# Merging the weight-chunk completion semaphores into one count, and priming the scatter semaphores of the expert loop

A Trainium2 kernel in raw Bass, reviewed for correctness before it was run.

## The reference

~~~python
import jax, jax.numpy as jnp
from jax import lax
import numpy as np
D_MODEL = 1024
BATCH = 1
SEQ = 256
DEPTH = 1
GRID_W = 64
NA_HEADS = 8
NA_HEAD_DIM = 64
NA_ROWS = 8
NA_COLS = 16
SWA_Q_HEADS = 8
SWA_KV_HEADS = 2
SWA_HEAD_DIM = 64
SWA_WINDOW = 128
SWA_BLOCK = 128
ROPE_THETA = 10000.0
N_EXPERTS = 32
TOP_K = 4
D_FF_EXPERT = 1024
SWIGLU_LIMIT = 7.0
SWIGLU_ALPHA = 1.702
EXPERT_BLOCK = 256
RMS_EPS = 1e-5
NA_WIDTH = NA_HEADS * NA_HEAD_DIM
SWA_Q_WIDTH = SWA_Q_HEADS * SWA_HEAD_DIM
SWA_KV_WIDTH = SWA_KV_HEADS * SWA_HEAD_DIM
IN_SIZES = (NA_WIDTH, NA_WIDTH, NA_WIDTH, SWA_Q_WIDTH, SWA_KV_WIDTH, SWA_KV_WIDTH, D_MODEL, D_MODEL)
D_IN = sum(IN_SIZES)
IN_SPLITS = tuple(int(v) for v in np.cumsum(IN_SIZES)[:-1])
kernel_name = 'hybrid_natten_swa_moe_encoder'
def rmsnorm(x, g):
    xf = x.astype(jnp.float32)
    y = xf * lax.rsqrt(jnp.mean(xf * xf, axis=-1, keepdims=True) + RMS_EPS)
    return (y * g.astype(jnp.float32)).astype(x.dtype)
def rope(x, pos):
    half = x.shape[-1] // 2
    inv_freq = ROPE_THETA ** (-jnp.arange(half, dtype=jnp.float32) / half)
    ang = pos.astype(jnp.float32)[:, None] * inv_freq[None, :]
    cos = jnp.cos(ang)[None, :, None, :]
    sin = jnp.sin(ang)[None, :, None, :]
    xf = x.astype(jnp.float32)
    x1, x2 = xf[..., :half], xf[..., half:]
    return jnp.concatenate([x1 * cos - x2 * sin, x2 * cos + x1 * sin], axis=-1).astype(x.dtype)
def neighborhood_attention(q, k, v, rpb):
    b, s, h, dh = q.shape
    rows = s // GRID_W
    kr = min(NA_ROWS, rows)
    scale = dh ** -0.5
    qg = q.reshape(b, rows, GRID_W, h, dh)
    kg = k.reshape(b, rows, GRID_W, h, dh)
    vg = v.reshape(b, rows, GRID_W, h, dh)
    col = np.arange(GRID_W)
    cstart = np.clip(col - NA_COLS // 2, 0, GRID_W - NA_COLS)
    cidx = cstart[:, None] + np.arange(NA_COLS)[None, :]
    rpb_c = rpb[:, :, cidx - col[:, None] + NA_COLS - 1]
    def one_row(r):
        rs = jnp.clip(r - kr // 2, 0, rows - kr)
        kw = lax.dynamic_slice_in_dim(kg, rs, kr, axis=1)[:, :, cidx]
        vw = lax.dynamic_slice_in_dim(vg, rs, kr, axis=1)[:, :, cidx]
        qr = lax.dynamic_index_in_dim(qg, r, axis=1, keepdims=False)
        sc = jnp.einsum('bchd,bicjhd->bhcij', qr, kw).astype(jnp.float32) * scale
        dr = rs + jnp.arange(kr) - r + NA_ROWS - 1
        bias = jnp.take(rpb_c, dr, axis=1).transpose(0, 2, 1, 3)
        sc = sc + bias[None].astype(jnp.float32)
        p = jax.nn.softmax(sc.reshape(b, h, GRID_W, kr * NA_COLS), axis=-1)
        p = p.reshape(b, h, GRID_W, kr, NA_COLS).astype(v.dtype)
        return jnp.einsum('bhcij,bicjhd->bchd', p, vw)
    out = lax.map(one_row, jnp.arange(rows))
    return out.transpose(1, 0, 2, 3, 4).reshape(b, s, h * dh)
def sliding_window_gqa(q, k, v, sinks):
    b, s, hq, dh = q.shape
    hkv = k.shape[2]
    grp = hq // hkv
    nb = s // SWA_BLOCK
    scale = dh ** -0.5
    pad = ((0, 0), (SWA_BLOCK, SWA_BLOCK), (0, 0), (0, 0))
    kp = jnp.pad(k, pad).reshape(b, nb + 2, SWA_BLOCK, hkv, dh)
    vp = jnp.pad(v, pad).reshape(b, nb + 2, SWA_BLOCK, hkv, dh)
    kband = jnp.concatenate([kp[:, :-2], kp[:, 1:-1], kp[:, 2:]], axis=2)
    vband = jnp.concatenate([vp[:, :-2], vp[:, 1:-1], vp[:, 2:]], axis=2)
    qb = q.reshape(b, nb, SWA_BLOCK, hkv, grp, dh)
    sc = jnp.einsum('bnqkgd,bnjkd->bkgnqj', qb, kband).astype(jnp.float32) * scale
    qpos = jnp.arange(SWA_BLOCK)[:, None]
    koff = jnp.arange(3 * SWA_BLOCK)[None, :] - SWA_BLOCK
    rel_ok = jnp.abs(koff - qpos) <= SWA_WINDOW
    kabs = jnp.arange(nb)[:, None] * SWA_BLOCK + koff
    in_seq = (kabs >= 0) & (kabs < s)
    mask = rel_ok[None, :, :] & in_seq[:, None, :]
    sc = jnp.where(mask[None, None, None], sc, -jnp.inf)
    sink = sinks.astype(jnp.float32).reshape(1, hkv, grp, 1, 1, 1)
    m = jnp.maximum(jnp.max(sc, axis=-1, keepdims=True), sink)
    e = jnp.exp(sc - m)
    p = (e / (jnp.sum(e, axis=-1, keepdims=True) + jnp.exp(sink - m))).astype(v.dtype)
    o = jnp.einsum('bkgnqj,bnjkd->bnqkgd', p, vband)
    return o.reshape(b, s, hq * dh)
def moe_clamped_swiglu(h, w_router, b_router, w1, b1, w2, b2):
    b, s, d = h.shape
    t = b * s
    xt = h.reshape(t, d)
    logits = (xt @ w_router + b_router).astype(jnp.float32)
    top_v, top_i = lax.top_k(logits, TOP_K)
    gates = jax.nn.softmax(top_v, axis=-1)
    n_assign = t * TOP_K
    e_id = top_i.reshape(n_assign).astype(jnp.int32)
    tok = jnp.arange(n_assign, dtype=jnp.int32) // TOP_K
    wts = gates.reshape(n_assign)
    order = jnp.argsort(e_id, stable=True)
    e_sorted = e_id[order]
    counts = jnp.bincount(e_id, length=N_EXPERTS)
    start = jnp.cumsum(counts) - counts
    padded = (counts + EXPERT_BLOCK - 1) // EXPERT_BLOCK * EXPERT_BLOCK
    pend = jnp.cumsum(padded)
    pstart = pend - padded
    dest = pstart[e_sorted] + jnp.arange(n_assign, dtype=jnp.int32) - start[e_sorted]
    n_rows = n_assign + N_EXPERTS * EXPERT_BLOCK
    n_blk = n_rows // EXPERT_BLOCK
    row_tok = jnp.full((n_rows,), t, jnp.int32).at[dest].set(tok[order])
    row_w = jnp.zeros((n_rows,), jnp.float32).at[dest].set(wts[order])
    blk_exp = jnp.minimum(jnp.searchsorted(pend, jnp.arange(n_blk) * EXPERT_BLOCK, side='right'), N_EXPERTS - 1)
    x_ext = jnp.concatenate([xt, jnp.zeros((1, d), xt.dtype)], axis=0)
    def expert_block(args):
        rows, ex = args
        xb = x_ext[rows]
        gu = xb @ w1[ex] + b1[ex]
        gate = jnp.minimum(gu[:, :D_FF_EXPERT], SWIGLU_LIMIT)
        up = jnp.clip(gu[:, D_FF_EXPERT:], -SWIGLU_LIMIT, SWIGLU_LIMIT)
        glu = gate * jax.nn.sigmoid(gate * SWIGLU_ALPHA)
        return ((up + 1.0) * glu) @ w2[ex] + b2[ex]
    yb = lax.map(expert_block, (row_tok.reshape(n_blk, EXPERT_BLOCK), blk_exp))
    contrib = yb.reshape(n_rows, d).astype(jnp.float32) * row_w[:, None]
    y = jax.ops.segment_sum(contrib, row_tok, num_segments=t + 1)[:t]
    return y.reshape(b, s, d).astype(h.dtype)
def setup_inputs(seed: int = 0) -> dict:
    key = jax.random.key(seed)
    ks = jax.random.split(key, 18)
    f32 = jnp.float32
    def nrm(k, shape, scale):
        return jax.random.normal(k, shape, f32) * scale
    return {
        'x': nrm(ks[0], (BATCH, SEQ, D_MODEL), 1.0),
        'norm1_g': 1.0 + nrm(ks[1], (DEPTH, D_MODEL), 0.02),
        'w_in': nrm(ks[2], (DEPTH, D_MODEL, D_IN), D_MODEL ** -0.5),
        'b_in': nrm(ks[3], (DEPTH, D_IN), 0.02),
        'na_rpb': nrm(ks[4], (DEPTH, NA_HEADS, 2 * NA_ROWS - 1, 2 * NA_COLS - 1), 0.5),
        'swa_sinks': nrm(ks[5], (DEPTH, SWA_Q_HEADS), 1.0),
        'w_up_a': nrm(ks[6], (DEPTH, NA_WIDTH, D_MODEL), NA_WIDTH ** -0.5),
        'w_up_b': nrm(ks[7], (DEPTH, SWA_Q_WIDTH, D_MODEL), SWA_Q_WIDTH ** -0.5),
        'w_out': nrm(ks[8], (DEPTH, D_MODEL, D_MODEL), D_MODEL ** -0.5),
        'norm2_g': 1.0 + nrm(ks[9], (DEPTH, D_MODEL), 0.02),
        'w_router': nrm(ks[10], (DEPTH, D_MODEL, N_EXPERTS), D_MODEL ** -0.5),
        'b_router': nrm(ks[11], (DEPTH, N_EXPERTS), 0.01),
        'w1': nrm(ks[12], (DEPTH, N_EXPERTS, D_MODEL, 2 * D_FF_EXPERT), D_MODEL ** -0.5),
        'b1': nrm(ks[13], (DEPTH, N_EXPERTS, 2 * D_FF_EXPERT), 0.02),
        'w2': nrm(ks[14], (DEPTH, N_EXPERTS, D_FF_EXPERT, D_MODEL), D_FF_EXPERT ** -0.5),
        'b2': nrm(ks[15], (DEPTH, N_EXPERTS, D_MODEL), 0.02),
        'final_g': 1.0 + nrm(ks[16], (D_MODEL,), 0.02),
    }
def reference(x, norm1_g, w_in, b_in, na_rpb, swa_sinks, w_up_a, w_up_b, w_out,
              norm2_g, w_router, b_router, w1, b1, w2, b2, final_g):
    b, s, _ = x.shape
    pos = jnp.arange(s, dtype=jnp.int32)
    for l in range(DEPTH):
        h = rmsnorm(x, norm1_g[l])
        proj = h @ w_in[l] + b_in[l]
        qa, ka, va, qb, kb, vb, ga, gb = jnp.split(proj, IN_SPLITS, axis=-1)
        oa = neighborhood_attention(
            qa.reshape(b, s, NA_HEADS, NA_HEAD_DIM),
            ka.reshape(b, s, NA_HEADS, NA_HEAD_DIM),
            va.reshape(b, s, NA_HEADS, NA_HEAD_DIM),
            na_rpb[l])
        ob = sliding_window_gqa(
            rope(qb.reshape(b, s, SWA_Q_HEADS, SWA_HEAD_DIM), pos),
            rope(kb.reshape(b, s, SWA_KV_HEADS, SWA_HEAD_DIM), pos),
            vb.reshape(b, s, SWA_KV_HEADS, SWA_HEAD_DIM),
            swa_sinks[l])
        merged = jax.nn.sigmoid(ga) * (oa @ w_up_a[l]) + jax.nn.sigmoid(gb) * (ob @ w_up_b[l])
        x = x + merged @ w_out[l]
        h2 = rmsnorm(x, norm2_g[l])
        x = x + moe_clamped_swiglu(h2, w_router[l], b_router[l], w1[l], b1[l], w2[l], b2[l])
    return rmsnorm(x, final_g)
_drawn_inputs = setup_inputs
def setup_inputs(seed=0):
    import zlib
    import numpy as np
    out = dict(_drawn_inputs(seed))
    spreads = {}
    factors = {'swa_sinks': 64.0,
     'b1': 14.988,
     'b2': 17.365,
     'final_g': 23.39,
     'norm1_g': 3.84,
     'norm2_g': 4.646,
     'b_router': 5.13}
    for name, (base, spread) in spreads.items():
        noise = np.random.default_rng([zlib.crc32(name.encode()), seed]).standard_normal(out[name].shape)
        drawn = base * np.exp(spread * noise) if base else spread * noise
        out[name] = __import__('jax').numpy.asarray(drawn.astype(out[name].dtype))
    for name, factor in factors.items():
        out[name] = (out[name] * factor).astype(out[name].dtype)
    return out
~~~

## The kernel before

This version passed the check below.

Parts that the change does not touch are left out, as marked.

~~~python
from contextlib import ExitStack
import numpy as np
import concourse.bass as bass
from concourse import mybir
F32 = mybir.dt.float32
I32 = mybir.dt.int32
ALU = mybir.AluOpType
ACT = mybir.ActivationFunctionType
AX = mybir.AxisListType
P = 128
D = 1024
T = 256
MT = T // P
KD = D // P
GRID_W, ROWS, NA_ROWS, NA_COLS = 64, 4, 8, 16
HEADS, DH = 8, 64
NA_W = HEADS * DH
KV_HEADS = 2
WINDOW = 128
THETA = 10000.0
E, TOPK, FF = 32, 4, 1024
LIMIT, ALPHA, EPS = 7.0, 1.702, 1e-5
D_IN = 3 * NA_W + NA_W + 2 * KV_HEADS * DH + 2 * D
SCALE = DH ** -0.5
CW = 256
SLOT_F = 2048
SLOTS = 12
N_IN = D_IN // CW
N_UP = 4
N_OUT = D // CW
PRE = N_IN + N_UP + N_OUT
W1_CH, W2_CH = D // P, FF // (2 * P)
CAP = 64
OVER = 16
OVER_MAX = T * TOPK // (CAP + 1)
NBC = E + OVER
DR = 6
RPB_W = 2 * NA_COLS - 1
RPB = (2 * NA_ROWS - 1) * RPB_W
NEG = -1.0e30
FAR = 4096.0
_W = [("ident", P), ("rot", P), ("dup", 2 * P), ("dup_rot", 2 * P), ("cos", T), ("sin", T),
      ("na_mask", GRID_W), ("swa_mask", MT * T), ("before", P), ("slot", P), ("over", OVER), ("expert", 1)]
CONST = {}
# ... lines 45 to 48 left out
CONST_W = _at
# ... lines 50 to 90 left out
def build_block(nc, consts, x_in, norm1_g, w_in, b_in, na_rpb, swa_sinks, w_up_a, w_up_b, w_out,
                norm2_g, w_router, b_router, w1, b1, w2, b2, final_g, out):
    with ExitStack() as ctx:
        def sb(name, shape, dt=F32):
            return ctx.enter_context(nc.sbuf_tensor(name, shape, dt))
        def sem(name):
            return ctx.enter_context(nc.semaphore(name))
# ... lines 98 to 165 left out
        from_j = sb("from_j", [E, OVER])
        sel_off = sb("sel_off", [E, OVER])
        ctrl = sb("ctrl", [1, OVER + 1], I32)
        b1_pick = sb("b1_pick", [E, CAP])
        bank = ctx.enter_context(nc.psum_tensor("bank", [P, 8, 512], F32))
        quarter = lambda b: bank[:, b, :].rearrange("p (a t) -> p a t", t=P)
        half_ = lambda b: bank[:, b, :].rearrange("p (a t) -> p a t", t=T)
        x_landed, consts_landed, vec_landed = sem("x_landed"), sem("consts_landed"), sem("vec_landed")
        attn_small_landed, bias_landed = sem("attn_small_landed"), sem("bias_landed")
        final_g_landed = sem("final_g_landed")
        route_landed, expert_bias_landed = sem("route_landed"), sem("expert_bias_landed")
        landed = [sem(f"chunk_landed{n}") for n in range(SLOTS)]
        chunk_used = sem("chunk_used")
        dve_step = sem("dve_step")
        pool_step = sem("pool_step")
        ones_set, ssq_dve, ssq_act = sem("ones_set"), sem("ssq_dve"), sem("ssq_act")
        msq_ready, rstd_ready, h_ready = sem("msq_ready"), sem("rstd_ready"), sem("h_ready")
        hT_done, hT_ready = sem("hT_done"), sem("hT_ready")
        vec_done, vec_ready = sem("vec_done"), sem("vec_ready")
        proj_done, proj_read_dve, proj_read_act = sem("proj_done"), sem("proj_read_dve"), sem("proj_read_act")
        masked_bias, rope_done, rope_ready = sem("masked_bias"), sem("rope_done"), sem("rope_ready")
        scores_done, max_ready, exp_ready = sem("scores_done"), sem("max_ready"), sem("exp_ready")
        prob_ready, probT_done, probT_ready = sem("prob_ready"), sem("probT_done"), sem("probT_ready")
        o_done, o_ready, sig_ready = sem("o_done"), sem("o_ready"), sem("sig_ready")
        up_done, merged_ready, wo_done, x2_ready = sem("up_done"), sem("merged_ready"), sem("wo_done"), sem("x2_ready")
        h2_ready, h2T_done, h2T_ready = sem("h2_ready"), sem("h2T_done"), sem("h2T_ready")
        logT_done, logT_ready, log_done = sem("logT_done"), sem("logT_ready"), sem("log_done")
        top_ready, top_exp, chosen_ready, count_done = sem("top_ready"), sem("top_exp"), sem("chosen_ready"), sem("count_done")
        place_ready, extra_ready, start_done = sem("place_ready"), sem("extra_ready"), sem("start_done")
        tr_done, tr_ready, list_done, ctrl_ready = sem("tr_done"), sem("tr_ready"), sem("list_done"), sem("ctrl_ready")
        pick_ready, pick_g_ready, b1_pick_ready = sem("pick_ready"), sem("pick_g_ready"), sem("b1_pick_ready")
        xg_done, xg_ready, xgT_done, xgT_ready = sem("xg_done"), sem("xg_ready"), sem("xgT_done"), sem("xgT_ready")
        gate_ready, sigm_ready, hid_ready = sem("gate_ready"), sem("sigm_ready"), sem("hid_ready")
        hidT_done, hidT_ready = sem("hidT_done"), sem("hidT_ready")
        scatT_done, scatT_ready, down_ready, scatter_done = sem("scatT_done"), sem("scatT_ready"), sem("down_ready"), sem("scatter_done")
        y_done, out_ready, out_stored = sem("y_done"), sem("out_ready"), sem("out_stored")
        def C(name):
            return cst[:, CONST[name]]
        def slot_of(chunk):
            return chunk % SLOTS
        def landings(chunk):
            return 16 * (chunk // SLOTS + 1)
        def expert_slot(c):
            return slot_of(PRE + c), landings(PRE + c)
        BLK = W1_CH + W2_CH
        assert BLK == SLOTS and N_IN * CW == D_IN
        UNITS = HEADS
        FIRST_U = 6
        ROPE_U = 3
        GATE_C = 9
        BS, BT, BO, BK = 3, 5, 7, 2
        BG, BU, BX, BH = 4, 5, 6, 7
# ... lines 218 to 224 left out
        def _(sp):
# ... lines 226 to 229 left out
            def chunk_source(n):
                if n < N_IN:
                    return w_in[0, :, n * CW:(n + 1) * CW].rearrange("(k p) n -> p k n", p=P)
                n -= N_IN
                if n < N_UP:
                    w = (w_up_a, w_up_b)[n % 2]
                    return w[0, :, n // 2 * 512:(n // 2 + 1) * 512].rearrange("(k p) n -> p k n", p=P)
                n -= N_UP
                return w_out[0, :, n * CW:(n + 1) * CW].rearrange("(k p) n -> p k n", p=P)
            for n in range(PRE):
                if n >= SLOTS:
                    sp.wait_ge(chunk_used, n - SLOTS + 1)
                src = chunk_source(n)
                dst = ring[:, slot_of(n), :].rearrange("p (k n) -> p k n", n=src.shape[2])
# ... lines 244 to 263 left out
            def load_expert(e, blk):
                one = bass.ds(e, 1)
                for c in range(BLK):
                    sp.wait_ge(chunk_used, blk * BLK + PRE + c - SLOTS + 1)
                    s = expert_slot(c)[0]
                    if c < W1_CH:
# ... lines 270 to 308 left out
        def _(pe):
# ... lines 310 to 320 left out
            def project(c):
                if c >= 3:
                    if c - 3 < GATE_C:
                        pe.wait_ge(proj_read_dve, c - 2)
                    else:
                        pe.wait_ge(proj_read_act, c - 3 - GATE_C + 1)
                if c % 3 == BK and c > GATE_C:
                    pe.wait_ge(rope_ready, 1)
                w = ring[:, slot_of(c), :].rearrange("p (k n) -> p k n", n=CW)
                pe.wait_ge(landed[slot_of(c)], landings(c))
                dst = half_(c % 3)
                for a in range(2):
                    for k in range(KD):
                        st = dict(start=k == 0, stop=k == KD - 1)
                        if c in (4, 5):
                            last = pe.matmul(dst[:, a, :], hT[:, k, a * P:(a + 1) * P], w[:, k, :], **st)
                        elif c == 8 and a == 1:
                            continue
                        else:
                            last = pe.matmul(dst[:, a, :], w[:, k, a * P:(a + 1) * P], hT[:, k, :], **st)
                if c == 8:
                    for m in range(MT):
                        for k in range(KD):
                            last = pe.matmul(dst[:, 1, m * P:(m + 1) * P], hT[:, k, m * P:(m + 1) * P],
                                             w[:, k, P:2 * P], start=k == 0, stop=k == KD - 1)
                last.then_inc(proj_done, 1)
            def give_back(c):
                pe.wait_ge(proj_done, c + 1)
                pe.sem_inc(chunk_used, 1)
            def scores(u):
                pair = u % 4
                if u == 0:
                    pe.wait_ge(proj_read_dve, 4)
                if u == 4:
                    pe.wait_ge(rope_ready, 1)
                if u:
                    pe.wait_ge(max_ready, u)
                for qt in range(MT):
                    for i in range(2):
                        rows = slice(DH * i, DH * i + DH)
                        q, k = (qaT, kaT[:, pair, :]) if u < 4 else (qbT[:], kbT[:, pair // 2, :])
                        last = pe.matmul(bank[:, BS + i, qt * T:(qt + 1) * T], q[rows, pair, qt * P:(qt + 1) * P],
                                         k[rows, :], start=True, stop=True)
                last.then_inc(scores_done, 1)
            def attend(u):
                pair = u % 4
                pe.wait_ge(prob_ready, u + 1)
                if u == ROPE_U:
# ... lines 369 to 376 left out
                if u == 0:
                    pe.wait_ge(proj_read_dve, 6)
                if u:
                    pe.wait_ge(o_ready, u)
                for kt in range(2):
                    for i in range(2):
                        col = (2 * pair + i) * DH if u < 4 else NA_W + pair // 2 * DH
                        last = pe.matmul(bank[DH * i:DH * i + DH, BO, 0:T], v_sb[:, kt, col:col + DH],
                                         probT[:, i, kt, :], start=kt == 0, stop=kt == 1)
                last.then_inc(o_done, 1)
            def rotate():
                pe.wait_ge(proj_read_dve, 9)
                pe.wait_ge(o_ready, ROPE_U)
                for b in range(4):
                    pe.matmul(half_(BT + b // 2)[:, b % 2, :], C("rot"), qbT[:, b, :], start=True, stop=True)
                for g in range(KV_HEADS):
                    pe.matmul(half_(BO)[:, g, :], C("dup")[:, g * P:(g + 1) * P], kraw[:], start=True, stop=True)
                    last = pe.matmul(half_(BK)[:, g, :], C("dup_rot")[:, g * P:(g + 1) * P], kraw[:],
                                     start=True, stop=True)
                last.then_inc(rope_done, 1)
            for c in range(FIRST_U):
                project(c)
                give_back(c)
            for c in range(FIRST_U, N_IN):
                u = c - FIRST_U
                if u == ROPE_U:
                    rotate()
                if u < UNITS:
                    scores(u)
                project(c)
                give_back(c)
                if u < UNITS:
                    attend(u)
            pe.wait_ge(o_ready, UNITS)
            pe.wait_ge(proj_read_act, N_IN - GATE_C)
            for n in range(N_UP):
                c, branch = N_IN + n, n % 2
                w = ring[:, slot_of(c), :].rearrange("p (k n) -> p k n", n=512)
                pe.wait_ge(landed[slot_of(c)], landings(c))
                for j in range(4):
                    for k in range(4):
                        last = pe.matmul(half_(2 * n + j // 2)[:, j % 2, :], w[:, k, j * P:(j + 1) * P],
                                         oT[:, 4 * branch + k, :], start=k == 0, stop=k == 3)
                last.then_inc(up_done, 1)
                pe.wait_ge(up_done, n + 1)
                pe.sem_inc(chunk_used, 1)
            for n in range(N_OUT):
                c = N_IN + N_UP + n
                w = ring[:, slot_of(c), :].rearrange("p (k n) -> p k n", n=CW)
                pe.wait_ge(landed[slot_of(c)], landings(c))
                for m in range(MT):
                    for k in range(KD):
                        if k in (0, 4):
                            pe.wait_ge(merged_ready, k // 4 + 1)
                        last = pe.matmul(half_(n)[:, m, :], merged[:, k, m * P:(m + 1) * P], w[:, k, :],
                                         start=k == 0, stop=k == KD - 1)
                last.then_inc(wo_done, 1)
                pe.wait_ge(wo_done, n + 1)
                pe.sem_inc(chunk_used, 1)
            for m in range(MT):
                pe.wait_ge(h2_ready, m + 1)
                for a in range(2):
                    for j in range(4):
                        k = 4 * a + j
                        last = pe.transpose(quarter(4 + 2 * m + a)[:, j, :], h2[:, m, k * P:(k + 1) * P], C("ident"))
                    last.then_inc(h2T_done, 1)
            pe.wait_ge(h2T_ready, 2 * MT)
            pe.wait_ge(route_landed, 48)
            for k in range(KD):
                last = pe.matmul(bank[0:E, 4, 0:T], wr[:, k, :], h2T[:, k, :], start=k == 0, stop=k == KD - 1)
            last.then_inc(logT_done, 1)
            pe.wait_ge(x2_ready, N_OUT)
            for m in range(MT):
                for a in range(2):
                    pe.matmul(bank[:, 2 * m + a, :], C("ident"), x[:, m, a * 512:(a + 1) * 512],
                              start=True, stop=False, skip_group_check=True)
            pe.wait_ge(logT_ready, 1)
            for m in range(MT):
# ... lines 455 to 485 left out
            last.then_inc(tr_done, 1)
            pe.wait_ge(tr_ready, 2)
            over = is_exp[:, E:NBC]
            for m in range(MT):
                tok = slice(m * P, (m + 1) * P)
                pe.matmul(bank[:, 5, m * OVER:(m + 1) * OVER], placeT[:, tok], over, start=True, stop=False)
                pe.matmul(bank[:, 5, m * OVER:(m + 1) * OVER], ones[0:E, :], sel_off[:], start=False, stop=True)
                pe.matmul(bank[:, 5, (2 + m) * OVER:(3 + m) * OVER], shareT[:, tok], over, start=True, stop=True)
            pe.matmul(bank[0:1, 5, 4 * OVER:5 * OVER], C("expert")[0:E, :], over, start=True, stop=True)
            pe.matmul(bank[0:1, 5, 5 * OVER:5 * OVER + 1], extra[:, 0:1], ones[0:E, 0:1],
                      start=True, stop=True).then_inc(list_done, 1)
            pe.wait_ge(expert_bias_landed, 32)
            for m in range(MT):
                for a in range(2):
                    pe.matmul(bank[:, 2 * m + a, :], shareT[:, m * P:(m + 1) * P], b2_sb[:, a * 512:(a + 1) * 512],
                              start=False, stop=False, skip_group_check=True)
            def expert_block(b):
                pe.wait_ge(xgT_ready, b + 1)
                pe.wait_ge(b1_pick_ready, b + 1)
                pe.wait_ge(scatT_ready, b)
                parts = [(BG, 0), (BG, 1), (BU, 0), (BU, 1)]
                for q, (bk, a) in enumerate(parts):
                    pe.matmul(bank[CAP * a:CAP * (a + 1), bk, :], b1_pick[:], b1_sb[:, q * 512:(q + 1) * 512],
                              start=True, stop=False)
                for k in range(W1_CH):
                    s, count = expert_slot(k)
                    pe.wait_ge(landed[s], b * 16 + count)
                    kT = xgT[:, (k % 4) * P + k // 4 * CAP:(k % 4) * P + (k // 4 + 1) * CAP]
                    for q, (bk, a) in enumerate(parts):
                        last = pe.matmul(bank[CAP * a:CAP * (a + 1), bk, :], kT, ring[:, s, q * 512:(q + 1) * 512],
                                         start=False, stop=k == W1_CH - 1)
                    last.then_inc(chunk_used, 1)
                pe.wait_ge(pick_ready, b + 2)
                gather()
                pe.wait_ge(hid_ready, b + 1)
                turn(BH, lambda j: hid[:, j * P:(j + 1) * P], 4, hidT_done)
                pe.wait_ge(pick_g_ready, b + 1)
                turn(BU, lambda m: pick_g[:, m, :], MT, scatT_done)
                pe.wait_ge(xg_ready, b + 2)
                turn_gathered()
                pe.wait_ge(hidT_ready, b + 1)
                for f in range(2 * W2_CH):
                    s, count = expert_slot(W1_CH + f // 2)
                    if f % 2 == 0:
                        pe.wait_ge(landed[s], b * 16 + count)
                    fT = hidT[:, (f % 4) * P + f // 4 * CAP:(f % 4) * P + (f // 4 + 1) * CAP]
                    for a in range(2):
                        last = pe.matmul(bank[CAP * a:CAP * (a + 1), BH, :], fT,
                                         ring[:, s, f % 2 * D + a * 512:f % 2 * D + (a + 1) * 512],
                                         start=f == 0, stop=f == 2 * W2_CH - 1)
                    if f % 2:
                        last.then_inc(chunk_used, 1)
                pe.wait_ge(down_ready, b + 1)
                pe.wait_ge(scatT_ready, b + 1)
                for m in range(MT):
                    for a in range(2):
                        rows = slice(CAP * a, CAP * (a + 1))
                        last = pe.matmul(bank[:, 2 * m + a, :], scatT[rows, m * P:(m + 1) * P], down_s[rows, :],
                                         start=False, stop=False, skip_group_check=True)
                last.then_inc(scatter_done, 1)
            pe.wait_ge(ctrl_ready, 1)
            with pe.Fori(0, E) as b:
                expert_block(b)
            n_over = pe.value_load(ctrl[0:1, OVER:OVER + 1], min_val=0, max_val=OVER_MAX)
            with pe.Fori(0, OVER_MAX) as j:
                with pe.If(j < n_over):
                    expert_block(j + E)
                pe.nop()
            for m in range(MT):
                for a in range(2):
                    last = pe.matmul(bank[:, 2 * m + a, :], zeros[0:1, 0:P], zeros[0:1, :],
                                     start=False, stop=True, skip_group_check=True)
            last.then_inc(y_done, 1)
        @block.vector
        def _(dve):
            ch = Chain(dve, dve_step)
            def square_sum(n, m):
                dve.tensor_tensor_reduce(out=(h if n == 0 else h2)[:, m, :], in0=x[:, m, :], in1=x[:, m, :], scale=1.0,
                                         scalar=0.0, op0=ALU.mult, op1=ALU.add,
                                         accum_out=ssq[:, n, m:m + 1]).then_inc(ssq_dve, 1)
            def mean_square(n):
                square_sum(n, 0)
                dve.wait_ge(ssq_dve, n + 1)
                dve.wait_ge(ssq_act, n + 1)
                dve.tensor_scalar(msq[:, n, :], ssq[:, n, :], 1.0 / D, EPS, ALU.mult, ALU.add).then_inc(msq_ready, 1)
                dve.wait_ge(rstd_ready, n + 1)
            dve.wait_ge(ones_set, 2)
            dve.wait_ge(x_landed, 16)
            mean_square(0)
            for m in range(MT):
                dve.tensor_scalar(h[:, m, :], x[:, m, :], rstd[:, 0, m:m + 1], None, ALU.mult).then_inc(h_ready, 1)
            dve.wait_ge(vec_done, 1)
            dve.tensor_copy(vec[:], bank[:, 4, 0:n_vec]).then_inc(vec_ready, 1)
            dve.wait_ge(vec_ready, 1)
            for g in range(2 * MT):
                m, a = g // 2, g % 2
                dve.wait_ge(hT_done, g + 1)
                g1 = vec[:, D_IN // P + 4 * a:D_IN // P + 4 * a + 4].rearrange("p (k o) -> p k o", o=1)
                dve.tensor_tensor(hT[:, 4 * a:4 * a + 4, m * P:(m + 1) * P], quarter(g),
                                  g1.to_broadcast([P, 4, P]), ALU.mult).then_inc(hT_ready, 1)
            def read_projection(c):
                dve.wait_ge(proj_done, c + 1)
                src = half_(c % 3)
                if c in (4, 5):
                    col = slice((c - 4) * CW, (c - 3) * CW)
                    bias = v_bias[:, col].rearrange("p (o n) -> p o n", o=1).to_broadcast([P, MT, CW])
                    last = dve.tensor_tensor(v_sb[:, :, col], src, bias, ALU.add)
                elif c == 8:
                    dve.tensor_scalar(kraw[:], src[:, 0, :], vec[:, 2 * c:2 * c + 1], None, ALU.add)
                    bias = v_bias[:, NA_W:].rearrange("p (o n) -> p o n", o=1).to_broadcast([P, MT, P])
                    last = dve.tensor_tensor(v_sb[:, :, NA_W:], src[:, 1, :].rearrange("p (m n) -> p m n", m=MT),
                                             bias, ALU.add)
                else:
                    for a in range(2):
                        b = 2 * c + a
                        bias = vec[:, b:b + 1]
                        if c < 2:
                            last = dve.tensor_scalar(qaT[:, b, :].rearrange("p (r c) -> p r c", c=GRID_W),
                                                     from_right(src[:, a, :]), bias, SCALE, ALU.add, ALU.mult)
                        elif c < 4:
                            last = dve.tensor_scalar(kaT[:, b - 4, :], src[:, a, :], bias, None, ALU.add)
                        else:
                            last = dve.tensor_scalar(qbT[:, b - 12, :], src[:, a, :], bias, SCALE, ALU.add, ALU.mult)
                last.then_inc(proj_read_dve, 1)
            def rotary():
                two = lambda n: C(n).rearrange("p (o t) -> p o t", o=1).to_broadcast([P, 2, T])
# ... lines 612 to 652 left out
                if u < 4:
                    dst, src = dst.rearrange("p (r c) -> p r c", c=GRID_W), from_right(src)
                dve.tensor_copy(dst, src).then_inc(o_ready, 1)
            for c in range(FIRST_U):
                if c == 4:
                    dve.wait_ge(attn_small_landed, 48)
                read_projection(c)
            for c in range(FIRST_U, FIRST_U + UNITS):
                u = c - FIRST_U
                if u == ROPE_U:
                    rotary()
                softmax(u)
                if c < GATE_C:
                    read_projection(c)
                read_output(u)
            dve.wait_ge(sig_ready, 2)
            for hf in range(2):
                ga, gb = gates[:, 4 * hf:4 * hf + 4, :], gates[:, KD + 4 * hf:KD + 4 * hf + 4, :]
                lifted = lambda b: bank[:, b:b + 2, :].rearrange("p b (a t) -> p (b a) t", t=T)
                dve.wait_ge(up_done, 2 * hf + 1)
                dve.tensor_tensor(ga, ga, lifted(4 * hf), ALU.mult)
                dve.wait_ge(up_done, 2 * hf + 2)
                ch.link(dve.tensor_tensor(gb, gb, lifted(4 * hf + 2), ALU.mult))
                dve.tensor_tensor(ga, ga, gb, ALU.add).then_inc(merged_ready, 1)
            for n in range(N_OUT):
                xs = x[:, :, n * CW:(n + 1) * CW]
                dve.wait_ge(wo_done, n + 1)
                dve.tensor_tensor(xs, xs, half_(n), ALU.add).then_inc(x2_ready, 1)
            dve.wait_ge(x2_ready, N_OUT)
            mean_square(1)
            dve.wait_ge(route_landed, 48)
            for m in range(MT):
                dve.scalar_tensor_tensor(out=h2[:, m, :], in0=x[:, m, :], scalar=rstd[:, 1, m:m + 1], in1=g2_b[:],
                                         op0=ALU.mult, op1=ALU.mult).then_inc(h2_ready, 1)
            for g in range(2 * MT):
                m, a = g // 2, g % 2
                dve.wait_ge(h2T_done, g + 1)
                dve.tensor_copy(h2T[:, 4 * a:4 * a + 4, m * P:(m + 1) * P], quarter(4 + g)).then_inc(h2T_ready, 1)
            dve.wait_ge(logT_done, 1)
            dve.tensor_scalar(logT, bank[0:E, 4, 0:T], br[:], None, ALU.add).then_inc(logT_ready, 1)
            dve.wait_ge(log_done, 1)
            ch.link(dve.tensor_copy(logit[:], bank[:, 5, 0:MT * E].rearrange("p (m e) -> p m e", m=MT)))
            for m in range(MT):
                last = dve.max(top8[:, m, :], logit[:, m, :])
            ch.link(last)
            dve.tensor_scalar(neg_top[:], top8[:, :, 0], -1.0, None, ALU.mult).then_inc(top_ready, 1)
# ... lines 699 to 746 left out
            dve.tensor_scalar(sel_off[:], from_j[:], 0.0, None, ALU.is_ge)
            ch.link(dve.tensor_scalar(over, from_j[:], extra[:, 0:1], None, ALU.is_lt))
            ch.link(dve.tensor_tensor(over, over, sel_off[:], ALU.mult))
            ch.link(dve.tensor_scalar(from_j[:], from_j[:], 1.0, -float(CAP), ALU.add, ALU.mult))
            dve.tensor_tensor(sel_off[:], from_j[:], over, ALU.mult).then_inc(tr_ready, 1)
            dve.wait_ge(tr_done, 1)
            dve.tensor_copy(shareT, bank[0:E, 4, 0:T])
            dve.tensor_copy(placeT, bank[0:E, 4, T:2 * T]).then_inc(tr_ready, 1)
            dve.wait_ge(list_done, 1)
            lists = bank[:, 5, 0:4 * OVER].rearrange("p (a m j) -> p a m j", a=2, m=MT)
            dve.tensor_copy(place[:, :, E:NBC], lists[:, 0])
            dve.tensor_copy(share[:, :, E:NBC], lists[:, 1])
            dve.tensor_copy(ctrl[:], bank[0:1, 5, 4 * OVER:5 * OVER + 1]).then_inc(ctrl_ready, 1)
            dve.wait_ge(ctrl_ready, 1)
            loop_base = ch.n
            STEPS = 2
            def expert_block(b):
                one, nxt = bass.ds(b, 1), bass.ds(b + 1, 1)
                ch.base, ch.n = b * STEPS + loop_base, 0
                dve.wait_ge(scatT_done, b)
                for m in range(MT):
                    last = dve.tensor_scalar(pick_g[:, m, :], C("slot"), place[:, m, one], share[:, m, one],
                                             ALU.is_equal, ALU.mult)
                last.then_inc(pick_g_ready, 1)
                dve.wait_ge(xg_done, b + 1)
                make_pick(nxt)
                dve.wait_ge(chunk_used, b * BLK + PRE + W1_CH)
                dve.tensor_scalar(gate_s, bank[:, BG, :], LIMIT, None, ALU.min).then_inc(gate_ready, 1)
                ch.link(dve.tensor_scalar(up_s, bank[:, BU, :], LIMIT, -LIMIT, ALU.min, ALU.max))
                dve.wait_ge(gate_ready, b + 1)
                ch.link(dve.scalar_tensor_tensor(out=up_s, in0=up_s, scalar=1.0, in1=gate_s, op0=ALU.add, op1=ALU.mult))
                dve.wait_ge(sigm_ready, b + 1)
                dve.tensor_tensor(hid, up_s, sig_s, ALU.mult).then_inc(hid_ready, 1)
                make_b1_pick(nxt)
                dve.wait_ge(hidT_done, b + 1)
                dve.tensor_copy(hidT, bank[:, BH, :]).then_inc(hidT_ready, 1)
                dve.wait_ge(chunk_used, b * BLK + PRE + BLK)
                dve.wait_ge(scatter_done, b)
                dve.tensor_copy(down_s, bank[:, BH, :]).then_inc(down_ready, 1)
                assert ch.n == STEPS
            with dve.Fori(0, E) as b:
                expert_block(b)
            n_over = dve.value_load(ctrl[0:1, OVER:OVER + 1], min_val=0, max_val=OVER_MAX)
            with dve.Fori(0, OVER_MAX) as j:
                with dve.If(j < n_over):
                    expert_block(j + E)
                dve.nop()
            dve.wait_ge(y_done, 1)
            dve.wait_ge(final_g_landed, 16)
            for m in range(MT):
                dve.tensor_copy(x[:, m, :], bank[:, 2 * m:2 * m + 2, :].rearrange("p b n -> p (b n)")).then_inc(x2_ready, 1)
            dve.wait_ge(x2_ready, N_OUT + MT)
            mean_square(2)
            for m in range(MT):
                dve.scalar_tensor_tensor(out=h2[:, m, :], in0=x[:, m, :], scalar=rstd[:, 2, m:m + 1], in1=gf_b,
                                         op0=ALU.mult, op1=ALU.mult).then_inc(out_ready, 1)
        @block.scalar
        def _(act):
            def square_sum(n, dst):
                act.activation(dst, x[:, 1, :], ACT.Square, accum_out=ssq[:, n, 1:2]).then_inc(ssq_act, 1)
            act.wait_ge(x_landed, 16)
            square_sum(0, h[:, 1, :])
            act.wait_ge(vec_ready, 1)
            for c in range(FIRST_U, N_IN):
                u = c - FIRST_U
                if u < UNITS:
                    s = prob[u % 2]
                    act.wait_ge(max_ready, u + 1)
                    if u >= 4:
                        act.activation(e_sink[:], e_sink[:], ACT.Exp)
                    for i in range(2):
                        for qt in range(MT):
                            last = act.activation(s[:, i, qt, :], s[:, i, qt, :], ACT.Exp,
                                                  bias=neg_mx[:, i, qt:qt + 1], accum_out=den[:, i, qt:qt + 1])
                    last.then_inc(exp_ready, 1)
                if c >= GATE_C:
                    act.wait_ge(proj_done, c + 1)
                    for a in range(2):
                        b = 2 * (c - GATE_C) + a
                        last = act.activation(gates[:, b, :], half_(c % 3)[:, a, :],
                                              ACT.Identity if u < UNITS else ACT.Sigmoid, bias=vec[:, 2 * c + a:2 * c + a + 1])
                    last.then_inc(proj_read_act, 1)
                if u < UNITS:
                    act.wait_ge(probT_done, u + 1)
                    if u:
                        act.wait_ge(o_done, u)
                    act.activation(probT[:].rearrange("p i k t -> p (i k t)"),
                                   bank[:, BT:BT + 2, :].rearrange("p b n -> p (b n)"), ACT.Identity).then_inc(probT_ready, 1)
                if u == UNITS - 1:
                    n = 2 * (c - GATE_C + 1)
                    act.wait_ge(proj_read_act, c - GATE_C + 1)
                    act.activation(gates[:, 0:n, :], gates[:, 0:n, :], ACT.Sigmoid).then_inc(sig_ready, 1)
            act.wait_ge(proj_read_act, N_IN - GATE_C)
            act.sem_inc(sig_ready, 1)
            act.wait_ge(x2_ready, N_OUT)
            square_sum(1, h2[:, 1, :])
            act.wait_ge(top_ready, 1)
            for m in range(MT):
                last = act.activation(share[:, m, 0:E], logit[:, m, :], ACT.Exp, bias=neg_top[:, m:m + 1])
            last.then_inc(top_exp, 1)
            def copy_gathered(b):
                act.wait_ge(xg_done, b + 1)
                act.activation(xg, bank[:, BX, :], ACT.Identity).then_inc(xg_ready, 1)
            def copy_gatheredT(b):
                act.wait_ge(xgT_done, b + 1)
                act.activation(xgT, bank[:, BX, :], ACT.Identity).then_inc(xgT_ready, 1)
            copy_gathered(0)
            copy_gatheredT(0)
            def expert_block(b):
                act.wait_ge(gate_ready, b + 1)
                act.activation(sig_s, gate_s, ACT.Sigmoid, scale=ALPHA).then_inc(sigm_ready, 1)
                copy_gathered(b + 1)
                act.wait_ge(scatT_done, b + 1)
                act.wait_ge(scatter_done, b)
                act.activation(scatT, bank[:, BU, 0:T], ACT.Identity).then_inc(scatT_ready, 1)
                copy_gatheredT(b + 1)
            with act.Fori(0, E) as b:
                expert_block(b)
            act.wait_ge(ctrl_ready, 1)
            n_over = act.value_load(ctrl[0:1, OVER:OVER + 1], min_val=0, max_val=OVER_MAX)
            with act.Fori(0, OVER_MAX) as j:
                with act.If(j < n_over):
                    expert_block(j + E)
                act.nop()
            act.wait_ge(x2_ready, N_OUT + MT)
            square_sum(2, h2[:, 1, :])
_INS = ["x", "norm1_g", "w_in", "b_in", "na_rpb", "swa_sinks", "w_up_a", "w_up_b", "w_out", "norm2_g",
        "w_router", "b_router", "w1", "b1", "w2", "b2", "final_g"]
def kernel(**inputs):
    import concourse.bacc as bacc
    from concourse.bass_utils import run_bass_kernel_spmd
    nc = bacc.Bacc("TRN2", target_bir_lowering=False, num_devices=1)
    arrays, args = {}, []
    for name, a in [("consts", shape_constants())] + [(n, np.ascontiguousarray(inputs[n])) for n in _INS]:
        arrays[f"in_{name}"] = a
        args.append(nc.dram_tensor(f"in_{name}", a.shape, mybir.dt.from_np(a.dtype), kind="ExternalInput").ap())
    out = nc.dram_tensor("out_0", (1, T, D), F32, kind="ExternalOutput").ap()
# ... lines 884 to 887 left out
~~~

## The change

The change makes `chunk_used` the single completion count for every streamed weight chunk. The last matmul of each projection, up-projection and output chunk increments it directly, so the PE no longer waits on its own result before handing a ring slot back, and `proj_done`, `up_done` and `wo_done` go away. In the expert loop, `scatT_done`, `scatT_ready` and `scatter_done` each start with one credit. Their waits then use `b + 1` and `b + 2`, which the block already needs for other waits.

~~~diff
--- before.py
+++ after.py
@@ -181,14 +181,14 @@
         ones_set, ssq_dve, ssq_act = sem("ones_set"), sem("ssq_dve"), sem("ssq_act")
         msq_ready, rstd_ready, h_ready = sem("msq_ready"), sem("rstd_ready"), sem("h_ready")
         hT_done, hT_ready = sem("hT_done"), sem("hT_ready")
         vec_done, vec_ready = sem("vec_done"), sem("vec_ready")
-        proj_done, proj_read_dve, proj_read_act = sem("proj_done"), sem("proj_read_dve"), sem("proj_read_act")
+        proj_read_dve, proj_read_act = sem("proj_read_dve"), sem("proj_read_act")
         masked_bias, rope_done, rope_ready = sem("masked_bias"), sem("rope_done"), sem("rope_ready")
         scores_done, max_ready, exp_ready = sem("scores_done"), sem("max_ready"), sem("exp_ready")
         prob_ready, probT_done, probT_ready = sem("prob_ready"), sem("probT_done"), sem("probT_ready")
         o_done, o_ready, sig_ready = sem("o_done"), sem("o_ready"), sem("sig_ready")
-        up_done, merged_ready, wo_done, x2_ready = sem("up_done"), sem("merged_ready"), sem("wo_done"), sem("x2_ready")
+        merged_ready, x2_ready = sem("merged_ready"), sem("x2_ready")
         h2_ready, h2T_done, h2T_ready = sem("h2_ready"), sem("h2T_done"), sem("h2T_ready")
         logT_done, logT_ready, log_done = sem("logT_done"), sem("logT_ready"), sem("log_done")
         top_ready, top_exp, chosen_ready, count_done = sem("top_ready"), sem("top_exp"), sem("chosen_ready"), sem("count_done")
         place_ready, extra_ready, start_done = sem("place_ready"), sem("extra_ready"), sem("start_done")
@@ -342,12 +342,9 @@
                     for m in range(MT):
                         for k in range(KD):
                             last = pe.matmul(dst[:, 1, m * P:(m + 1) * P], hT[:, k, m * P:(m + 1) * P],
                                              w[:, k, P:2 * P], start=k == 0, stop=k == KD - 1)
-                last.then_inc(proj_done, 1)
-            def give_back(c):
-                pe.wait_ge(proj_done, c + 1)
-                pe.sem_inc(chunk_used, 1)
+                last.then_inc(chunk_used, 1)
             def scores(u):
                 pair = u % 4
                 if u == 0:
                     pe.wait_ge(proj_read_dve, 4)
@@ -395,17 +392,15 @@
                                      start=True, stop=True)
                 last.then_inc(rope_done, 1)
             for c in range(FIRST_U):
                 project(c)
-                give_back(c)
             for c in range(FIRST_U, N_IN):
                 u = c - FIRST_U
                 if u == ROPE_U:
                     rotate()
                 if u < UNITS:
                     scores(u)
                 project(c)
-                give_back(c)
                 if u < UNITS:
                     attend(u)
             pe.wait_ge(o_ready, UNITS)
             pe.wait_ge(proj_read_act, N_IN - GATE_C)
@@ -416,11 +411,9 @@
                 for j in range(4):
                     for k in range(4):
                         last = pe.matmul(half_(2 * n + j // 2)[:, j % 2, :], w[:, k, j * P:(j + 1) * P],
                                          oT[:, 4 * branch + k, :], start=k == 0, stop=k == 3)
-                last.then_inc(up_done, 1)
-                pe.wait_ge(up_done, n + 1)
-                pe.sem_inc(chunk_used, 1)
+                last.then_inc(chunk_used, 1)
             for n in range(N_OUT):
                 c = N_IN + N_UP + n
                 w = ring[:, slot_of(c), :].rearrange("p (k n) -> p k n", n=CW)
                 pe.wait_ge(landed[slot_of(c)], landings(c))
@@ -429,11 +422,9 @@
                         if k in (0, 4):
                             pe.wait_ge(merged_ready, k // 4 + 1)
                         last = pe.matmul(half_(n)[:, m, :], merged[:, k, m * P:(m + 1) * P], w[:, k, :],
                                          start=k == 0, stop=k == KD - 1)
-                last.then_inc(wo_done, 1)
-                pe.wait_ge(wo_done, n + 1)
-                pe.sem_inc(chunk_used, 1)
+                last.then_inc(chunk_used, 1)
             for m in range(MT):
                 pe.wait_ge(h2_ready, m + 1)
                 for a in range(2):
                     for j in range(4):
@@ -501,9 +492,9 @@
                               start=False, stop=False, skip_group_check=True)
             def expert_block(b):
                 pe.wait_ge(xgT_ready, b + 1)
                 pe.wait_ge(b1_pick_ready, b + 1)
-                pe.wait_ge(scatT_ready, b)
+                pe.wait_ge(scatT_ready, b + 1)
                 parts = [(BG, 0), (BG, 1), (BU, 0), (BU, 1)]
                 for q, (bk, a) in enumerate(parts):
                     pe.matmul(bank[CAP * a:CAP * (a + 1), bk, :], b1_pick[:], b1_sb[:, q * 512:(q + 1) * 512],
                               start=True, stop=False)
@@ -535,15 +526,17 @@
                                          start=f == 0, stop=f == 2 * W2_CH - 1)
                     if f % 2:
                         last.then_inc(chunk_used, 1)
                 pe.wait_ge(down_ready, b + 1)
-                pe.wait_ge(scatT_ready, b + 1)
+                pe.wait_ge(scatT_ready, b + 2)
                 for m in range(MT):
                     for a in range(2):
                         rows = slice(CAP * a, CAP * (a + 1))
                         last = pe.matmul(bank[:, 2 * m + a, :], scatT[rows, m * P:(m + 1) * P], down_s[rows, :],
                                          start=False, stop=False, skip_group_check=True)
                 last.then_inc(scatter_done, 1)
+            pe.sem_inc(scatT_done, 1)
+            pe.sem_inc(scatter_done, 1)
             pe.wait_ge(ctrl_ready, 1)
             with pe.Fori(0, E) as b:
                 expert_block(b)
             n_over = pe.value_load(ctrl[0:1, OVER:OVER + 1], min_val=0, max_val=OVER_MAX)
@@ -583,9 +576,9 @@
                 g1 = vec[:, D_IN // P + 4 * a:D_IN // P + 4 * a + 4].rearrange("p (k o) -> p k o", o=1)
                 dve.tensor_tensor(hT[:, 4 * a:4 * a + 4, m * P:(m + 1) * P], quarter(g),
                                   g1.to_broadcast([P, 4, P]), ALU.mult).then_inc(hT_ready, 1)
             def read_projection(c):
-                dve.wait_ge(proj_done, c + 1)
+                dve.wait_ge(chunk_used, c + 1)
                 src = half_(c % 3)
                 if c in (4, 5):
                     col = slice((c - 4) * CW, (c - 3) * CW)
                     bias = v_bias[:, col].rearrange("p (o n) -> p o n", o=1).to_broadcast([P, MT, CW])
@@ -668,16 +661,16 @@
             dve.wait_ge(sig_ready, 2)
             for hf in range(2):
                 ga, gb = gates[:, 4 * hf:4 * hf + 4, :], gates[:, KD + 4 * hf:KD + 4 * hf + 4, :]
                 lifted = lambda b: bank[:, b:b + 2, :].rearrange("p b (a t) -> p (b a) t", t=T)
-                dve.wait_ge(up_done, 2 * hf + 1)
+                dve.wait_ge(chunk_used, N_IN + 2 * hf + 1)
                 dve.tensor_tensor(ga, ga, lifted(4 * hf), ALU.mult)
-                dve.wait_ge(up_done, 2 * hf + 2)
+                dve.wait_ge(chunk_used, N_IN + 2 * hf + 2)
                 ch.link(dve.tensor_tensor(gb, gb, lifted(4 * hf + 2), ALU.mult))
                 dve.tensor_tensor(ga, ga, gb, ALU.add).then_inc(merged_ready, 1)
             for n in range(N_OUT):
                 xs = x[:, :, n * CW:(n + 1) * CW]
-                dve.wait_ge(wo_done, n + 1)
+                dve.wait_ge(chunk_used, N_IN + N_UP + n + 1)
                 dve.tensor_tensor(xs, xs, half_(n), ALU.add).then_inc(x2_ready, 1)
             dve.wait_ge(x2_ready, N_OUT)
             mean_square(1)
             dve.wait_ge(route_landed, 48)
@@ -762,9 +755,9 @@
             STEPS = 2
             def expert_block(b):
                 one, nxt = bass.ds(b, 1), bass.ds(b + 1, 1)
                 ch.base, ch.n = b * STEPS + loop_base, 0
-                dve.wait_ge(scatT_done, b)
+                dve.wait_ge(scatT_done, b + 1)
                 for m in range(MT):
                     last = dve.tensor_scalar(pick_g[:, m, :], C("slot"), place[:, m, one], share[:, m, one],
                                              ALU.is_equal, ALU.mult)
                 last.then_inc(pick_g_ready, 1)
@@ -780,9 +773,9 @@
                 make_b1_pick(nxt)
                 dve.wait_ge(hidT_done, b + 1)
                 dve.tensor_copy(hidT, bank[:, BH, :]).then_inc(hidT_ready, 1)
                 dve.wait_ge(chunk_used, b * BLK + PRE + BLK)
-                dve.wait_ge(scatter_done, b)
+                dve.wait_ge(scatter_done, b + 1)
                 dve.tensor_copy(down_s, bank[:, BH, :]).then_inc(down_ready, 1)
                 assert ch.n == STEPS
             with dve.Fori(0, E) as b:
                 expert_block(b)
@@ -819,9 +812,9 @@
                             last = act.activation(s[:, i, qt, :], s[:, i, qt, :], ACT.Exp,
                                                   bias=neg_mx[:, i, qt:qt + 1], accum_out=den[:, i, qt:qt + 1])
                     last.then_inc(exp_ready, 1)
                 if c >= GATE_C:
-                    act.wait_ge(proj_done, c + 1)
+                    act.wait_ge(chunk_used, c + 1)
                     for a in range(2):
                         b = 2 * (c - GATE_C) + a
                         last = act.activation(gates[:, b, :], half_(c % 3)[:, a, :],
                                               ACT.Identity if u < UNITS else ACT.Sigmoid, bias=vec[:, 2 * c + a:2 * c + a + 1])
@@ -855,12 +848,13 @@
             def expert_block(b):
                 act.wait_ge(gate_ready, b + 1)
                 act.activation(sig_s, gate_s, ACT.Sigmoid, scale=ALPHA).then_inc(sigm_ready, 1)
                 copy_gathered(b + 1)
-                act.wait_ge(scatT_done, b + 1)
-                act.wait_ge(scatter_done, b)
+                act.wait_ge(scatT_done, b + 2)
+                act.wait_ge(scatter_done, b + 1)
                 act.activation(scatT, bank[:, BU, 0:T], ACT.Identity).then_inc(scatT_ready, 1)
                 copy_gatheredT(b + 1)
+            act.sem_inc(scatT_ready, 1)
             with act.Fori(0, E) as b:
                 expert_block(b)
             act.wait_ge(ctrl_ready, 1)
             n_over = act.value_load(ctrl[0:1, OVER:OVER + 1], min_val=0, max_val=OVER_MAX)
~~~

## The check

The check is the build for the chip, then a run in the instruction-level simulator with its race detector on. The run must end, and the outputs must be finite and agree with the reference within bounds. The ways it can end:

A. it passes
B. a data race: two accesses to the same memory (SBUF, PSUM or DRAM) that nothing orders, a PSUM bank conflict among them
C. a semaphore race: a wait that different increments can meet, or an increment or clear that is not ordered with a wait and can change what the wait sees
D. deadlock or hang: instructions wait on each other for ever, whether the build finds the cycle, the simulator stops, or the run times out
E. NaN or inf turns up in an output or on the way
F. wrong values: finite, but they differ from the reference by more than the check allows
G. a read of memory that was never written or still holds another tile's data, or an access out of bounds
H. the build refuses the kernel: no space, an operand or instruction that the hardware rules do not allow, or a check of the builder such as low-precision accumulation
I. the chip stops the program with an error

## The review, before the run

**`chunk_used` counts.** `D_IN` is 1536 + 512 + 256 + 2048 = 4352, so `N_IN` is 17 and `PRE` is 17 + 4 + 4 = 25.
- `project(c)` runs once for each c from 0 to 16 in order and increments once. This includes c = 8, where `last` is reassigned by the extra loop. After it the count is c + 1, which `read_projection` (c < 9) and ACT (c >= 9) wait for.
- Up chunk n brings the count to 18 + n. DVE waits for `N_IN + 2 * hf + 1` and `+ 2`: 18 and 19, then 20 and 21.
- Output chunk n brings it to 22 + n, matching `N_IN + N_UP + n + 1`.
- The expert loop starts at 25, as before. `b * BLK + PRE + W1_CH` and the SP's ring waits still hold.

Every increment comes from a PE matmul, and the Trainium skill's page on TensorE says matmuls complete in program order. Each threshold is therefore met by one particular increment.

**Ring slots.** SP overwrites a slot after `chunk_used >= n - SLOTS + 1`, meaning the last matmul of chunk n − 12 has completed. The increment is now attached to that matmul, as the expert loop already did.

**What the removed PE self-waits ordered.** Apart from SP, for its ring slots, no other engine depended on them, so what remains is reuse of PSUM banks.
- Projection banks 0 to 2: `project(c)` waits for `proj_read_dve` or `proj_read_act` of chunk c − 3. Bank `BK` also waits for `rope_ready`.
- `rotate` writes banks 2, 5, 6 and 7 after `proj_read_dve` 9 and `o_ready` 3.
- The up chunks write banks 0 to 7 after `o_ready` 8 and `proj_read_act` 8.
- The output chunks write banks 0 to 3 after `merged_ready` 1. DVE signals that after reading `lifted(0)` and `lifted(2)`, with the `ch.link` between.
- The h2 transposes into banks 4 to 7 wait for `h2_ready`, which follows both `lifted` halves.
- The identity matmuls into banks 0 to 3 wait for `x2_ready`.

Running ahead of its own matmuls lets the PE reach no bank whose reader is still busy. Both halves of a projection bank are finished before the increment, so no reader meets a writer there.

**Scatter semaphores, first trips.** Each has one prime, and every visible wait rises by one.
- `scatT_done`: 1 from the prime, then b + 2 after block b. DVE waits for b + 1 before rewriting `pick_g`; ACT waits for b + 2 before reading `BU`.
- `scatT_ready`: ACT primes 1. PE waits for b + 1 before reusing `BU` and for b + 2 before the scatter.
- `scatter_done`: PE primes 1. DVE and ACT wait for b + 1 before overwriting `down_s` and `scatT`.

At b = 0 the waits that the primes meet were for zero before, so the primes permit nothing new. In overflow blocks `j + E` continues from 32 with the same offset.

**Can a later increment meet a primed wait?**
- The second `scatT_done` follows `pick_g_ready` 1, which DVE signals after its wait for 1.
- The second `scatter_done` follows `down_ready` 1 and `scatT_ready` 2, which come after both first waits on it.
- The second `scatT_ready` follows `gate_ready` 1, which needs W1 matmuls issued after PE's first wait.

All three are ordered. `sem_inc` runs on the sequencer without waiting for earlier engine work, but a prime publishes no data.

**Deadlock.** No prime sits behind a wait that needs it: PE's come before `ctrl_ready`, and ACT's follows `copy_gatheredT(0)`, which does not use these semaphores. The earlier phases lose waits and gain none.

**Numerics and shapes.** No operand, access pattern or accumulation flag changes.

**Least trusted place.** The lines not shown could still name `proj_done`, `up_done` or `wo_done`, or wait on a scatter semaphore with the old count. The likeliest are the SP loads after the chunk loop. The visible helper calls give no sign of it: `softmax`, `rotary` and `turn` have semaphores of their own or passed in.

Chances: A 90%, B 3%, C 2%, D 2%, E 0%, F 1%, G 0%, H 2%, I 0%.

Forecast: A

## The result

The version passed the check.

## Which parts matter

Each of these was run through the same check:

- the change without its part at lines 185 to 190 (from `proj_done, proj_read_dve, proj_read_act = sem("proj_done"), sem("proj_`) of the kernel before: passed the check

## Why

**One count for every chunk.** `chunk_used` now rises once per chunk, on that chunk's last matmul: `last.then_inc(chunk_used, 1)`. Projections give 1 to 17 (`N_IN` = 4352 / 256), up chunks 18 to 21, output chunks 22 to 25, and `PRE` is 25. The moved waits match: `c + 1` for projections, `N_IN + 2 * hf + 1` and `+ 2`, then `N_IN + N_UP + n + 1`. The expert thresholds such as `b * BLK + PRE + W1_CH` start from the same 25 as before.

All these increments come from PE matmuls, and the Trainium skill's page on TensorE says matmuls complete in program order. A threshold therefore means one particular chunk is finished. Keeping an extra `pe.sem_inc(chunk_used, 1)` would have doubled the count, so readers of PSUM and SP's ring loads would have been released early (not run). So would attaching the increment for c = 8 before its extra loop, which writes `dst[:, 1, ...]` (not run).

**Running ahead of its own matmuls.** The PE no longer waits for its own result; bank reuse rests on the readers' signals.
- From c = 3 on, a projection waits on `proj_read_dve` or `proj_read_act` of chunk c − 3.
- The up chunks wait for `o_ready` and `proj_read_act`.
- Output chunks write banks 0 to 3 only after `merged_ready` reaches 1, which follows DVE's reads of those banks.

**Primed scatter semaphores.** Each gets one increment before the loop, and every wait shown rises by one. At b = 0 the former waits for 0 become waits for 1, which the prime meets. The real handoffs become waits for 2, which it cannot meet alone.

Two slips would have broken this:
- `act.wait_ge(scatT_done, b + 1)` left unraised would be met at b = 0 by the prime. ACT could then read `bank[:, BU, 0:T]` while the PE is still to transpose `pick_g` into it (not run).
- Without `act.sem_inc(scatT_ready, 1)`, the PE's `pe.wait_ge(scatT_ready, b + 1)` stands ahead of its W1 matmuls. ACT's increment stands late in its own block, behind `gate_ready`, which DVE signals only after those matmuls. The PE would wait on ACT, and ACT, through DVE, on the PE (not run).

**No stray increment meets a wait.** Block 0's increment of `scatT_done` needs `pick_g_ready` 1, which DVE signals after its wait for 1. That of `scatter_done` needs `down_ready` 1 and `scatT_ready` 2, both signalled after first waits on `scatter_done`. That of `scatT_ready` needs `gate_ready` 1, and so W1 matmuls issued after the PE's wait for 1.

**What the evidence does not settle.** The one run with a part left out kept the declarations at lines 185 to 190 and also passed. It shows only that declaring the three old semaphores again does no harm. No run isolates a count, a prime or a raised wait. The pass covers this input's routing, and whether it enters the overflow branch is not shown.

## On a chip

The simulator pass covers ordering as the simulator models it, and nothing shown ran on a chip. The Trainium skill's PSUM page says a collision on one bank and quadrant raises an error and is not arbitrated, so the bank reuse, which rests on readers' signals, matters there; by the code, each reuse examined has such a signal. Whether dropping the PE's self-waits saves time is not shown.

## The review in hindsight

The forecast was right. Two steps decided it. The review laid the whole run of `chunk_used` out in numbers, 17, 21 and 25, against each moved wait. It then asked for each primed semaphore "Can a later increment meet a primed wait?" and found the handshake that keeps block 0's increment behind the first waits.

It also replaced the removed self-waits with the signals that now order each bank, rather than assuming the removal was free.

Its least trusted place was a leftover name or old count in the lines not shown. The pass argues against that, and no visible line raised it. No real flaw shows in its steps. It did not say which waits would have deadlocked or raced had one prime or one raised wait been left out, and that would have made plain why the edits belong together.

## What to carry to other kernels

When several completion semaphores are merged into one, write out the running total at each phase boundary and check every moved wait against it. Also confirm that no wait on it can be met by different increments, as here, where one engine makes them all, by instructions that complete in program order. When a producer's wait on itself is removed, list every bank it can now reach early and find the reader's signal that guards each. When a semaphore is primed, check that every wait on it moved by the same amount and that no later increment can meet the first waits in the prime's place.
